# A change to a kernel

A Trainium2 kernel in raw Bass. Each change is traced through the code before it is run; then its result is given, and at the end why.

## The inputs

From the reference program:

~~~python
D_MODEL = 1024
BATCH = 1
SEQ = 1024
DEPTH = 4
DEC_BATCH = 8
DEC_SEQ = 1
PAST_LEN = 1024
PAGE_SIZE = 128
N_MIXERS = 3
N_LAYERS_A = (DEPTH + 2) // 3
N_LAYERS_B = (DEPTH + 1) // 3
N_LAYERS_C = DEPTH // 3
NORM_EPS = 1e-6
LN_EPS = 1e-5
A_EXPAND = 2
D_A = A_EXPAND * D_MODEL
CHUNK = 128
A_GROUPS = 4
HEAD_DIM = 64
N_HEADS = D_MODEL // HEAD_DIM
N_KV_HEADS = N_HEADS // 8
Q_PER_KV = N_HEADS // N_KV_HEADS
WINDOW = 128
ROPE_THETA = 10000.0
D_RNN = D_MODEL
C_BLOCKS = 4
C_BLOCK_W = D_RNN // C_BLOCKS
CONV_W = 4
LRU_C = 8.0
kernel_name = 'hybrid_gmlp_swa_rglru_decode_step'
~~~

The reference program's inputs, by name, type and shape:

~~~text
x_prompt: float32 [1, 1024, 1024]
x_sample: float32 [8, 1, 1024]
cache_b_k: float32 [1, 8, 128, 2, 64]
cache_b_v: float32 [1, 8, 128, 2, 64]
state_c_conv: float32 [1, 8, 3, 1024]
state_c_h: float32 [1, 8, 1024]
norm_pre: float32 [4, 1024]
norm_post: float32 [4, 1024]
a_w_in: float32 [2, 1024, 6144]
a_ln_g: float32 [2, 2048]
a_ln_b: float32 [2, 2048]
a_w_s: float32 [2, 4, 128, 128]
a_b_s: float32 [2, 4, 128]
a_w_out: float32 [2, 2048, 1024]
b_w_in: float32 [1, 1024, 2304]
b_sinks: float32 [1, 16]
b_w_out: float32 [1, 1024, 1024]
c_w_in: float32 [1, 1024, 2048]
c_conv_w: float32 [1, 4, 1024]
c_conv_b: float32 [1, 1024]
c_w_a: float32 [1, 4, 256, 256]
c_b_a: float32 [1, 1024]
c_w_x: float32 [1, 4, 256, 256]
c_b_x: float32 [1, 1024]
c_lam: float32 [1, 1024]
c_w_out: float32 [1, 1024, 1024]
~~~

## The kernel

This version passes the check below. Parts that the changes do not touch are left out, as marked.

~~~python
from contextlib import ExitStack
import numpy as np
import concourse.bass as bass
from concourse import mybir
F32 = mybir.dt.float32
F32R = mybir.dt.float32r
ALU = mybir.AluOpType
ACT = mybir.ActivationFunctionType
AX = mybir.AxisListType
P = 128
D = 1024
KT = D // P
# ... lines 13 to 22 left out
NBLK = T // WIN
# ... lines 24 to 46 left out
        at = self.unit, self.result, self.plain
# ... lines 48 to 53 left out
        self.sem, self.base = sem, base
    def at(self, n):
        return self.sem, n + self.base
# ... lines 57 to 75 left out
def build(nc, io):
    with ExitStack() as ctx:
# ... lines 78 to 85 left out
        def at(name, offset, shape, dtype=F32):
            size = 4
            for n in shape[1:]:
                size *= n
            assert offset + size <= END, (name, offset + size - END)
            return nc.alloc_sbuf_tensor_at(name, shape, dtype, offset=offset)
# ... lines 92 to 123 left out
        ps = ctx.enter_context(nc.psum_tensor("ps", [P, 8, 512], F32))
# ... lines 125 to 141 left out
        for i, kind in enumerate("abca"):
# ... lines 143 to 216 left out
            if kind == "b":
# ... lines 218 to 243 left out
                L.sm = at(n + "sm", o, [P, 4, 2]); o += 32
# ... lines 245 to 256 left out
                L.ss = at(n + "ss", rope_at + 2 * TILE + NS * 32 * 4, [P, 2, WIN + 1])
# ... lines 258 to 260 left out
                L.PV, L.Dy, L.Hh, L.Lo, L.zs, L.ssS, L.ssE = s("PV"), s("Dy"), s("Hh"), s("Lo"), s("zs"), s("ssS"), s("ssE")
                L.ssX, L.ssN, L.ssT, L.ssP, L.ssO, L.ssY = s("ssX"), s("ssN"), s("ssT"), s("ssP"), s("ssO"), s("ssY")
# ... lines 263 to 325 left out
        for L in layers:
# ... lines 327 to 391 left out
        STEPS = 4 * NBLK
# ... lines 393 to 403 left out
        def late_end(i):
            return [p for p in pieces_ended(step_pieces(i)) if p >= LATE]
# ... lines 406 to 416 left out
        def _(sp):
# ... lines 418 to 543 left out
            for L, prev in zip(layers, [None] + layers):
                while u < L.u1:
# ... lines 546 to 586 left out
                    if L.kind == "b" and u == L.u1 - KT + 2:
                        sp.wait_ge(*L.Hh.at(STEPS))
# ... lines 589 to 603 left out
        def _(pool):
            def normals(L):
                for i in range(STEPS):
# ... lines 607 to 621 left out
        def _(pe):
# ... lines 623 to 832 left out
                u, r = u + 3 * MA, r + A_PLAIN
                first = L.y_hi, Tiles([(L.y_lo, k) for k in range(KT)])
                pe.wait_ge(*L.comb.at(4 * A_PAIRS - 1))
                unit(ring(u), 0, u, r, *first, lambda k: L.y_low.at(k + 1))
                pe.wait_ge(*L.comb.at(4 * A_PAIRS))
                unit(ring(u + 1), 1, u + 1, r + 1, *first)
                turn(MA - 1)
                unit(ring(u + 2), 0, u + 2, r + 2, *first)
                mixing(MA - 1)
                unit(ring(u + 3), 1, u + 3, r + 3, *first)
                later_units(2, KT, u, r, *first)
                u, r = u + KT, r + KT
                second = (Tiles([(L.y_hi_x, k) if k < A_EARLY else (L.y_hi, k) for k in range(KT)]),
                          Tiles([(L.y_lo, KT + k) for k in range(KT)]))
                units(LAST, u, r, *second, lambda k: L.y_low.at(KT + k + 1))
                last_triple(L, *second)
            class Tiles:
                def __init__(self, places):
                    self.places = places
                def __getitem__(self, key):
                    a, k, c_ = key
                    t, m = self.places[k]
                    return t[a, m, c_]
            def layer_b(L):
                u, r = L.u0, L.r0
                pe.wait_ge(*L.vf_done.at(1))
                pe.wait_ge(*L.root.at(CH))
                for b in range(NBLK):
                    mm = nc.tensor.transpose(ps[:, 6 + b // 4, (b % 4) * P:(b % 4 + 1) * P],
                                             L.vf[:, b * P:(b + 1) * P], ident[:, :])
                mm.then_inc(L.v_tr.sem, 1)
                unit(ring(u + 4), 0, u + 4, r + 4, L.h_hi, L.h_lo)
                pe.wait_ge(*L.vtok_done.at(1))
                nc.tensor.transpose(ps[0:NS, 6, 0:P], L.vf[:, T:NT], ident[:, :]).then_inc(L.v_tr.sem, 1)
                unit(ring(u + 5), 1, u + 5, r + 5, L.h_hi, L.h_lo)
                def piece(p, first=0, end=KT):
                    w, ch = u + piece_unit(p), piece_part(p)
                    if ch == 0 and first == 0:
                        pe.wait_ge(w_lo_done, weighed(w))
                    if first == 0:
                        if p >= 2:
                            pe.wait_ge(*L.piece_read.at(p - 1))
                        else:
                            pe.wait_ge(evac[0], 3 * ((r + 6) // 2))
                    for k in range(first, end):
                        for t, (wt, mv) in enumerate(((w_hi, L.h_hi), (w_hi, L.h_lo), (w_lo, L.h_hi))):
                            mm = nc.tensor.matmul(ps[:, p % 2, 0:CW], wt[:, ring(w), k, :], mv[:, k, part(ch)],
                                                  start=(k == 0 and t == 0), stop=(k == KT - 1 and t == 2))
                    if end == KT:
                        mm.then_inc(result, 1)
                def scores(i):
                    qd, n = divmod(i, NBLK)
                    if n == 0:
                        pe.wait_ge(*L.rotated.at(2 * qd + 2))
                    if i == 0:
                        pe.wait_ge(*L.kset.at(1))
                        pe.wait_ge(evac[0], 3 * ((r + 6) // 2))
                        pe.wait_ge(evac[1], 3 * ((r + 6) // 2))
                    else:
                        pe.wait_ge(*L.B.at(i))
                    for t in range(2):
                        for half in range(2):
                            rows = slice(HD * half, HD * half + HD)
                            mm = nc.tensor.matmul(ps[:, 2 + half, t * 2 * WIN:(t + 1) * 2 * WIN],
                                                  L.q[rows, 2 * qd + t, n * WIN:(n + 1) * WIN],
                                                  L.kd[rows, qd // 2, n * WIN:(n + 2) * WIN], start=True, stop=True)
                    mm.then_inc(L.S.sem, 1)
                def turns(i):
                    pe.wait_ge(*L.C.at(i + 1))
                    if i:
                        pe.wait_ge(*L.PC.at(i))
                    for sb_ in range(2):
                        for h in range(4):
                            for half in range(2):
                                rows = slice(HD * half, HD * half + HD)
                                o = (4 * sb_ + h) * HD
                                mm = nc.tensor.transpose(ps[:, 4 + half, o:o + HD],
                                                         L.sc[rows, i % 2, h, sb_ * WIN:(sb_ + 1) * WIN], ident[rows, rows])
                    mm.then_inc(L.TP.sem, 1)
                def values(i):
                    qd, n = divmod(i, NBLK)
                    kv = qd // 2
                    pe.wait_ge(*L.PC.at(i + 1))
                    if i >= 2:
                        pe.wait_ge(*L.Dy.at(i - 1))
                    else:
                        pe.wait_ge(*L.vtok_done.at(2))
                    for sb_ in range(2):
                        for half in range(2):
                            mm = nc.tensor.matmul(ps[HD * half:HD * half + HD, 6, (i % 2) * 2 * WIN:(i % 2 + 1) * 2 * WIN],
                                                  L.vtok[:, n + sb_, HD * kv:HD * kv + HD],
                                                  L.pt[:, i % 2, sb_, half * 2 * WIN:(half + 1) * 2 * WIN],
                                                  start=(sb_ == 0), stop=(sb_ == 1))
                    mm.then_inc(L.PV.sem, 1)
                def out_part(j, ch, ks):
                    w, slot = u + 18 + j, j % 2
                    for k in ks:
                        for t, (wt, mv) in enumerate(((w_hi, L.y_hi), (w_hi, L.y_lo), (w_lo, L.y_hi))):
                            mm = nc.tensor.matmul(ps[:, 3 * slot + ch, 0:CW], wt[:, ring(w), k, :], mv[:, k, ch * CW:(ch + 1) * CW],
                                                  start=(k == 0 and t == 0), stop=(k == KT - 1 and t == 2))
                    return mm
                def sample_scores():
                    pe.wait_ge(*L.zs.at(1))
                    for b in range(NS):
                        j, g = divmod(b, 4)
                        mm = nc.tensor.matmul(ps[32 * g:32 * g + 32, 7, j * (WIN + 1):(j + 1) * (WIN + 1)],
                                              L.qz[:, b, :], L.kc[:, b, :], start=True, stop=True)
                    mm.then_inc(L.ssS.sem, 1)
                def sample_turns():
                    pe.wait_ge(*L.ssN.at(1))
                    for j in range(2):
                        nc.tensor.transpose(ps[:, 7, j * P:(j + 1) * P], L.ss[:, j, 0:WIN], ident[:, :])
                    nc.tensor.matmul(ps[0:NS, 7, 2 * P:2 * P + NH], L.last[:, :], L.sel[:, 0:NH], start=True, stop=True
                                     ).then_inc(L.ssT.sem, 1)
                def sample_values():
                    pe.wait_ge(*L.ssP.at(1))
                    o = 2 * P + NH
                    nc.tensor.matmul(ps[:, 7, o:o + P], L.v8[0:NS, :], L.zo[0:NS].rearrange("p a b -> p (a b)"),
                                     start=True, stop=False)
                    for b in range(NS):
                        j, g = divmod(b, 4)
                        mm = nc.tensor.matmul(ps[:, 7, o + b * NH:o + (b + 1) * NH], L.vc[:, b, :],
                                              L.pts[:, j, 32 * g:32 * g + NH], start=False, stop=(b == NS - 1))
                    mm.then_inc(L.ssO.sem, 1)
                for i in range(2):
                    piece(i)
                    scores(i)
                for i in range(STEPS):
                    now = step_pieces(i)
                    for p, first, end in now[:1]:
                        piece(p, first, end)
                    if i == 27:
                        pe.wait_ge(w_lo_done, weighed(u + 18))
                        pe.wait_ge(*L.piece_read.at(36))
                        pe.wait_ge(*L.Lo.at(19))
                        out_part(0, 0, range(0, 3))
                    if i == 28:
                        out_part(0, 0, range(3, 6))
                    if i == 29:
                        pe.wait_ge(*L.Lo.at(22))
                        out_part(0, 1, range(0, 3))
                    if i == 30:
                        out_part(0, 1, range(3, 6))
                    if i == STEPS - 1:
                        pe.wait_ge(w_lo_done, weighed(u + 19))
                        pe.wait_ge(*L.B.at(STEPS))
                        out_part(1, 0, range(0, 6))
                    if i:
                        values(i - 1)
                    for p, first, end in now[1:]:
# ... lines 983 to 991 stand in the diff
                        scores(i + 2)
                    turns(i)
                sample_values()
                pe.wait_ge(*L.Lo.at(30))
                out_part(0, 1, range(6, KT))
                values(STEPS - 1)
                out_part(1, 0, range(6, KT))
                pe.wait_ge(*L.PC.at(STEPS))
                out_part(1, 1, range(KT))
                pe.wait_ge(*L.Lo.at(STEPS))
                pe.wait_ge(*L.y_lo_done.at(1))
                for j in range(2):
                    out_part(j, 2, range(KT)).then_inc(result, 3)
                later_units(1, LAST, u + 18, r + 18, L.y_hi, L.y_lo)
                last_triple(L, L.y_hi, L.y_lo)
            def layer_c(L):
                u, r = L.u0, L.r0
                later_units(2, KT, u, r, L.h_hi, L.h_lo)
                def g_unit(m):
                    r_ = L.g_result(m)
                    u_ = u + KT + 3 * (m // 2) + 1 + m % 2
                    unit(ring(u_), r_ % 2, u_, r_, L.h_hi, L.h_lo)
                def gate_unit(n):
                    u_ = u + KT + 3 * n
                    first = L.gate_result(2 * n, 0)
                    pe.wait_ge(w_lo_done, weighed(u_))
                    pe.wait_ge(*L.xsplit.at(2 * n + 2))
                    for q in range(4):
                        slot = (first + q) % 2
                        pe.wait_ge(evac[slot], 3 * ((first + q) // 2))
                        for i in range(2):
                            for t, (wt, mv) in enumerate(((w_hi, L.xc_hi[:, i]), (w_hi, L.xc_lo[i]), (w_lo, L.xc_hi[:, i]))):
                                for ch in range(CH):
                                    mm = nc.tensor.matmul(ps[:, 3 * slot + ch, 0:CW], wt[:, ring(u_), 2 * q + i, :],
                                                          mv[:, ch * CW:(ch + 1) * CW],
                                                          start=(i == 0 and t == 0), stop=(i == 1 and t == 2))
                        mm.then_inc(result, 3)
                for n in range(4):
                    gate_unit(n)
                    g_unit(2 * n)
                    g_unit(2 * n + 1)
                units(LAST, u + KT + 12, r + KT + 24, L.y_hi, L.y_lo, lambda k: L.y_lo_done.at(k + 1))
                last_triple(L, L.y_hi, L.y_lo)
            pe.wait_ge(setup, 1)
            for L, prev in zip(layers, [None] + layers):
                first_pair(L, prev)
                if L.kind == "a":
                    layer_a(L)
                elif L.kind == "b":
                    layer_b(L)
                else:
                    layer_c(L)
            post(layers[-1], 2)
        @block.scalar
        def _(act):
            act.dma_start(g_pre[:], io["g_pre"]).then_inc(gains, 16)
            nc.scalar.preload_act_table_set("natural_log_exp_and_others")
            def w_high(u):
                if u < N_UNITS:
                    act.wait_ge(w_loaded[ring(u)], 16 * (ordinal[u] // W_RING + 1))
                    nc.scalar.activation(w_hi[:, ring(u)], w_raw[:, ring(u)], ACT.Copy).then_inc(w_hi_done, 1)
            def cross(prev, L):
                def out_squares(j, c):
                    slot = triple_slot(j)
                    if prev.kind == "a":
                        if j == 2:
                            act.wait_ge(result, triple_done(prev, j, c))
                            act.dma_start(x[:, 2:2 + A_EARLY, part(c)], prev.saved.rearrange("k p n -> p k n")[:, 2:2 + A_EARLY, part(c)]
                                          ).then_inc(x_own[c], 16)
                        act.wait_ge(*prev.acc_done.at(LAST + TRIPLE.index((j, c)) + 1))
                        src = prev.acc[:, LAST + j, part(c)]
                    else:
                        act.wait_ge(result, triple_done(prev, j, c))
                        src = ps[:, 3 * slot + c, 0:CW]
                    if j < 2 and (j, c) != (0, 0):
                        squares = [t for t in TRIPLE if t[0] < 2]
                        act.wait_ge(*summed(prev, *squares[squares.index((j, c)) - 1]))
                    nc.scalar.activation(rx[:, part(c)] if j == 2 else sq_own[:, :], src, ACT.Square).then_inc(prev.ysq_done.sem, 1)
                    gain = g_post[:, prev.i, LAST + j:LAST + j + 1]
                    if prev.kind == "a":
# ... lines 1072 to 1074 left out
                def inverse_root(c, sums, signal, copies=1):
                    nc.scalar.activation(rx[:, part(c)], sums, ACT.Ln, scale=1.0 / (copies * D), bias=eps[:, 0:1])
                    nc.scalar.drain()
                    nc.scalar.activation(rx[:, part(c)], rx[:, part(c)], ACT.Exp, scale=-0.5).then_inc(signal.sem, 1)
# ... lines 1079 to 1101 left out
                if prev is None:
# ... lines 1103 to 1110 left out
                    w_high(1)
                    tiles(0, range(4, KT))
                else:
# ... lines 1114 to 1116 left out
                    def next_weight(j):
                        if L is not None:
                            w_high(L.u0 + j)
                    w_high(prev.u1 - 1)
# ... lines 1121 to 1144 left out
                if L is not None:
# ... lines 1146 to 1149 left out
                    w_high(L.u0 + 2)
# ... lines 1151 to 1164 left out
                    w_high(L.u0 + 3)
# ... lines 1166 to 1168 left out
            def out_single(L, r):
                for m in range(LAST):
                    w_high(L.u1 - KT + m + 2)
# ... lines 1172 to 1176 left out
            def layer_a(L):
# ... lines 1178 to 1253 left out
                def inverse_deviation():
                    nc.scalar.preload_act_table_set("natural_log_exp_and_others")
                    for c in range(CH):
# ... lines 1257 to 1259 left out
                        nc.scalar.activation(L.rstd[:, part(c)], L.rstd[:, part(c)], ACT.Exp, scale=-0.5).then_inc(L.rstd_done.sem, 1)
# ... lines 1261 to 1277 left out
                w_high(L.u0 + 4)
# ... lines 1279 to 1282 left out
                w_high(L.u0 + 5)
# ... lines 1284 to 1296 left out
                for p in range(A_PAIRS):
                    m = p - V_PAIRS
                    for i in range(N_OPS):
# ... lines 1300 to 1333 left out
                        if p == A_PAIRS - 1 and i in (4, 5):
                            w_high(L.u0 + 3 * MA + i - 4)
# ... lines 1336 to 1340 left out
                def evacuate(m):
# ... lines 1342 to 1344 left out
                    w_high(L.u0 + 3 * MA + m + 2)
# ... lines 1346 to 1352 left out
                        for n in range(KT, KT + A_EARLY):
                            high_part(n)
                act.wait_ge(result, 3 * (r + KT))
                high_part(KT + A_EARLY)
                evacuate(KT - 1)
                for m in range(KT + A_EARLY + 1, MA):
                    high_part(m)
                act.dma_start(io["av"][L.j], v_new[:]).then_inc(L.vout.sem, 16)
                for m in range(LAST):
                    w_high(L.u1 - KT + m + 2)
                    act.wait_ge(*L.acc_done.at(m + 1))
                    act.wait_ge(*L.yssq_done.at(m)) if m else None
                    nc.scalar.activation(sqt[:], L.acc[:, m, :], ACT.Square).then_inc(L.ysq_done.sem, 1)
                    nc.scalar.activation(L.acc[:, m, :], L.acc[:, m, :], ACT.Copy, scale=g_post[:, L.i, m:m + 1])
                act.wait_ge(*L.vout.at(16))
            def layer_b(L):
                def swap(src):
                    for a in range(4):
                        b = a ^ 1
                        rows, other = slice(32 * a, 32 * a + 32), slice(32 * b, 32 * b + 32)
                        act.dma_start(L.sw[rows, :], src(other)).then_inc(L.sw_done.sem, 16)
                act.wait_ge(*L.in_done.at(1))
                swap(lambda rows: L.kf[rows, :])
                def q_swap(j, m):
                    act.wait_ge(*L.in_done.at(j + 1))
                    act.wait_ge(*L.rotated.at(m))
                    swap(lambda rows: L.q[rows, m, :])
                def silu(j, m):
                    act.wait_ge(*L.in_done.at(j + 1))
                    nc.scalar.activation(L.gate[:, m, :], L.gate[:, m, :], ACT.Silu).then_inc(L.act_done.sem, 1)
                def unit_end(j):
                    is_q, m = piece_tile(3 * (j - 6))
                    if not is_q and m % 2:
                        silu(j - 1, m - 1)
                        silu(j, m)
                    w_high(L.u0 + j + 2)
                w_high(L.u0 + 4)
                act.wait_ge(*L.k_rot.at(1))
                q_swap(2, 0)
                w_high(L.u0 + 5)
                for kv in range(2):
                    for half in range(2):
                        nc.scalar.activation(L.kd[64 * half:64 * half + 64, kv, P:P + NT], L.kf[64 * kv:64 * kv + 64, :], ACT.Copy)
                nc.scalar.drain().then_inc(L.kset.sem, 1)
                q_swap(3, 1)
                for m in range(2):
                    silu(4 + m, m)
                    w_high(L.u0 + 6 + m)
                def gate_tanh(p):
                    act.wait_ge(*L.piece_read.at(p + 1))
                    if p == LATE + 1:
                        act.wait_ge(*L.rotated.at(KT))
                    if p >= LATE + 2:
                        act.wait_ge(*L.gate_done.at(p - LATE - 1))
                    nc.scalar.activation(L.th[p % 2][:], L.gate[:, 6 + p % 2, part(piece_part(p))], ACT.Tanh).then_inc(L.gate_th.sem, 1)
                def exps(i):
                    p = i % 2
                    act.wait_ge(*L.B.at(i + 1))
                    for h in range(4):
                        nc.scalar.activation(L.sc[:, p, h, :], L.sc[:, p, h, :], ACT.Exp, scale=-1.0,
                                             bias=L.mx[:, p, 0, h:h + 1], accum_out=L.mx[:, p, 2, h:h + 1])
                    act.wait_ge(*L.sink_less.at(i + 1))
                    nc.scalar.activation(L.mx[:, p, 3, :], L.mx[:, p, 3, :], ACT.Exp)
                    nc.scalar.drain().then_inc(L.X.sem, 1)
                def copies(i):
                    act.wait_ge(*L.TP.at(i + 1))
                    if i >= 2:
                        act.wait_ge(*L.PV.at(i - 1))
                    nc.scalar.activation(L.pt[:, i % 2].rearrange("p s (h a n) -> p a (s h) n", a=2, n=HD),
                                         ps[:, 4:6, :].rearrange("p a (x n) -> p a x n", n=HD), ACT.Copy).then_inc(L.PC.sem, 1)
                def highs(i):
                    qd, n = divmod(i, NBLK)
                    cols = slice(n * WIN, (n + 1) * WIN)
                    act.wait_ge(*L.Dy.at(i + 1))
                    nc.scalar.activation(L.y_hi[:, 2 * qd:2 * qd + 2, cols], L.gate[:, 2 * qd:2 * qd + 2, cols], ACT.Copy
                                         ).then_inc(L.Hh.sem, 1)
                def ended(i):
                    for j in units_ended(i):
                        unit_end(j)
                    if i == 22:
# ... lines 1433 to 1438 stand in the diff
                    if i:
# ... lines 1440 to 1458 stand in the diff
                highs(STEPS - 1)
                act.wait_ge(consts, 16 * n_consts)
                nc.scalar.activation(layers[2].sp[:, 0], cvec[:, 7], ACT.Abs)
                nc.scalar.drain()
                nc.scalar.activation(layers[2].sp[:, 0], layers[2].sp[:, 0], ACT.Exp, scale=-1.0).then_inc(layers[2].sp_e.sem, 1)
                out_single(L, L.r0 + 2 * KT + 2)
            def layer_c(L):
                def y_high(m):
                    act.wait_ge(*L.y_done.at(m + 1))
                    nc.scalar.activation(L.y_hi[:, m, :], L.it[:, m % 2, :], ACT.Copy).then_inc(L.y_hi_done.sem, 1)
                def square_root(m):
                    nc.scalar.activation(L.rc[m % 2][:], L.rc[m % 2][:], ACT.Sqrt).then_inc(L.root2.sem, 1)
                def silu(m):
                    act.wait_ge(*L.in_done.at(m + 1))
                    nc.scalar.activation(L.gate[:, m, :], L.gate[:, m, :], ACT.Silu).then_inc(L.g_act.sem, 1)
                def conv_high(n):
                    act.wait_ge(*L.conv_done.at(2 * n + 2))
                    for t in range(2):
                        nc.scalar.activation(L.xc_hi[:, t, :], L.xc[:, 2 * n + t, :], ACT.Copy).then_inc(L.xh.sem, 1)
                def gate(m, q, dst, vec):
                    res = L.gate_result(m, q)
                    act.wait_ge(result, 3 * (res + 1))
                    nc.scalar.activation(chunks(dst[:, m % 2, :]), psum_result(res % 2), ACT.Sigmoid, bias=cvec[:, vec, m:m + 1])
                    nc.scalar.drain().then_inc(evac[res % 2], 3)
                for m in range(2, KT):
                    w_high(L.u0 + 2 + m)
                    if m == 4:
                        conv_high(0)
                nc.scalar.preload_act_table_set("sigmoid_and_others")
                act.wait_ge(*L.sp_done.at(1))
                def r_gate(m):
                    if m >= 2:
                        act.wait_ge(*L.used.at(m - 1))
                    gate(m, 0, L.rt, 5)
                def i_gate(m):
                    if m >= 2:
                        act.wait_ge(*L.y_lo_done.at(m - 1))
                    gate(m, 1, L.it, 6)
                    nc.scalar.drain().then_inc(L.sig.sem, 1)
                def tanh(m):
                    nc.scalar.activation(L.rc[m % 2][:], L.rt[:, m % 2, :], ACT.Tanh, scale=L.sp[:, 1, m:m + 1])
                def exp(m):
                    nc.scalar.activation(L.rt[:, m % 2, :], L.rt[:, m % 2, :], ACT.Exp, scale=L.sp[:, 2, m:m + 1])
                    nc.scalar.drain().then_inc(L.th.sem, 1)
                def multiplier(m):
                    act.wait_ge(*L.pm.at(m + 1))
                    square_root(m)
                def both(func, m):
                    func(m)
                    func(m + 1)
                for n in range(4):
                    m = 2 * n
                    if n:
                        silu(m - 1)
                    r_gate(m)
                    i_gate(m)
                    if n:
                        w_high(L.u0 + KT + 3 * n + 1)
                    r_gate(m + 1)
                    if n:
                        y_high(m - 1)
                    i_gate(m + 1)
                    w_high(L.u0 + KT + 3 * n + 2)
                    both(tanh, m)
                    both(exp, m)
                    if n < 3:
                        conv_high(n + 1)
                    both(multiplier, m)
                    w_high(L.u0 + KT + 3 * n + 3)
                    silu(m)
                    y_high(m)
                silu(KT - 1)
                y_high(KT - 1)
                w_high(L.u0 + KT + 13)
                out_single(L, L.r0 + KT + 24)
            for L, prev in zip(layers, [None] + layers):
                cross(prev, L)
                (layer_a if L.kind == "a" else layer_b if L.kind == "b" else layer_c)(L)
            cross(layers[-1], None)
        @block.vector
        def _(dve):
# ... lines 1540 to 1976 left out
            def layer_b(L):
# ... lines 1978 to 2045 left out
                def gate_silu(p):
                    dve.wait_ge(*L.gate_th.at(p - LATE + 1))
                    g = L.gate[:, 6 + p % 2, part(piece_part(p))]
                    V.scalar_tensor_tensor(g, L.th[p % 2][:], 1.0, g, ALU.add, ALU.mult).then_inc(L.gate_done.sem, 1)
                    V.drain()
# ... lines 2051 to 2059 left out
                                               L.mask[:, min(n, 1), :], -SCALE, L.minus_sink[:, 4 * qd + h:4 * qd + h + 1],
                                               ALU.add, ALU.min, L.mx[:, p, 0, h:h + 1])
                    V.drain().then_inc(L.B.sem, 1)
                    V.tensor_tensor(L.mx[:, p, 3, :], L.sink[:, 4 * qd:4 * qd + 4], L.mx[:, p, 0, :], ALU.add)
                    V.drain().then_inc(L.sink_less.sem, 1)
                def outputs(i):
                    qd, n = divmod(i, NBLK)
                    dve.wait_ge(*L.PV.at(i + 1))
                    if n == 0 and qd < 3:
                        dve.wait_ge(*L.act_done.at(2 * qd + 2))
                    g = L.gate[:, 2 * qd:2 * qd + 2, cols(n)]
                    V.tensor_tensor(g, ps[:, 6, (i % 2) * 2 * WIN:(i % 2 + 1) * 2 * WIN].rearrange("p (t n) -> p t n", t=2), g, ALU.mult
                                    ).then_inc(L.Dy.sem, 1)
                def lows(i):
                    qd, n = divmod(i, NBLK)
                    dve.wait_ge(*L.Hh.at(i + 1))
                    V.tensor_tensor(L.y_lo[:, 2 * qd:2 * qd + 2, cols(n)], L.gate[:, 2 * qd:2 * qd + 2, cols(n)],
                                    L.y_hi[:, 2 * qd:2 * qd + 2, cols(n)], ALU.subtract).then_inc(L.Lo.sem, 1)
                W1 = WIN + 1
                def sample_keys():
                    V.memset(L.qz[:], 0.0)
                    V.drain()
                    for kv in range(2):
                        for half in range(2):
                            V.tensor_copy(L.qz[HD * kv:HD * kv + HD, :, 8 * kv + half:8 * kv + 8:2],
                                          L.q[HD * half:HD * half + HD, 4 * kv:4 * kv + 4, T:NT].rearrange("p t b -> p b t"))
                    dve.wait_ge(*L.at_in.at(16 * 7))
                    for kv in range(2):
                        rows = slice(HD * kv, HD * kv + HD)
                        V.tensor_copy(L.kc[rows, :, WIN], L.kd[rows, kv, P + T:P + NT])
                    V.drain().then_inc(L.zs.sem, 1)
                def sample_maxima():
                    dve.wait_ge(*L.ssS.at(1))
                    V.tensor_scalar(L.ss[:], ps[:, 7, 0:2 * W1].rearrange("p (j n) -> p j n", j=2), SCALE, None, ALU.mult)
                    V.drain()
                    V.tensor_reduce(L.sm[:, 0], L.ss[:], AX.X, ALU.max)
                    V.drain()
                    V.tensor_tensor(L.sm[:, 0], L.sm[:, 0], L.sk[:], ALU.max)
                    V.drain()
                    V.tensor_tensor(L.ss[:], L.ss[:], L.sm[:, 0].rearrange("p (e o) -> p e o", o=1).to_broadcast([P, 2, W1]),
                                    ALU.subtract)
                    V.tensor_tensor(L.sm[:, 2], L.sk[:], L.sm[:, 0], ALU.subtract)
                    V.drain().then_inc(L.ssE.sem, 1)
                def sample_normals():
                    dve.wait_ge(*L.ssX.at(1))
                    V.tensor_reduce(L.sm[:, 1], L.ss[:], AX.X, ALU.add)
                    V.drain()
                    V.tensor_tensor(L.sm[:, 1], L.sm[:, 1], L.sm[:, 2], ALU.add)
                    V.drain()
                    V.reciprocal(L.sm[:, 3], L.sm[:, 1])
                    V.drain()
                    V.tensor_tensor(L.ss[:], L.ss[:], L.sm[:, 3].rearrange("p (e o) -> p e o", o=1).to_broadcast([P, 2, W1]),
                                    ALU.mult)
                    V.drain()
                    V.tensor_tensor(L.last[:].rearrange("p (j g) -> p j g", j=2),
                                    L.ss[:, :, WIN:W1].to_broadcast([P, 2, 4]),
                                    L.sel[:, NH:NH + 4].rearrange("p (o g) -> p o g", o=1).to_broadcast([P, 2, 4]), ALU.mult)
                    V.drain().then_inc(L.ssN.sem, 1)
                def sample_probs():
                    dve.wait_ge(*L.ssT.at(1))
                    V.tensor_copy(L.pts[:].rearrange("p j n -> p (j n)"), ps[:, 7, 0:2 * P])
                    V.tensor_tensor(L.zo[0:NS], ps[0:NS, 7, 2 * P:2 * P + NH].rearrange("p (o h) -> p o h", o=1).to_broadcast([NS, NS, NH]),
                                    L.dx[0:NS], ALU.mult)
                    V.drain().then_inc(L.ssP.sem, 1)
                def sample_outputs():
                    dve.wait_ge(*L.ssO.at(1))
                    o = 2 * P + NH
                    for kv in range(2):
                        src = ps[HD * kv:HD * kv + HD, 7, o:o + P].rearrange("p (b k t r) -> p k r t b", b=NS, k=2, t=4)
                        for half in range(2):
                            rows = slice(HD * half, HD * half + HD)
                            V.tensor_tensor(L.ys[rows, 4 * kv:4 * kv + 4, :], src[:, kv, half], L.gate[rows, 4 * kv:4 * kv + 4, T:NT],
                                            ALU.mult)
                    V.drain().then_inc(L.ssY.sem, 1)
                read_piece(0)
                dve.wait_ge(*L.at_in.at(16 * 5))
                V.tensor_scalar(L.minus_sink[:], L.sink[:], -1.0, None, ALU.mult)
                V.drain()
                maxima(0)
                to_rotate = []
# ... lines 2140 to 2145 stand in the diff
                    if i:
                        outputs(i - 1)
                    if i >= 2:
                        lows(i - 2)
                    for p in pieces_ended(now[1:]):
                        read_piece(p)
                    for j in units_ended(i - 1) if i else []:
                        w_low(L.u0 + j + 2)
                        is_q, m = piece_tile(3 * (j - 6))
                        if is_q:
                            to_rotate += [(m, ch) for ch in range(CH)]
# ... lines 2157 to 2164 stand in the diff
                        w_low(L.u0 + 19)
                    if i == 23:
# ... lines 2167 to 2175 stand in the diff
                outputs(STEPS - 1)
                dve.wait_ge(*L.ssH.at(1))
                V.tensor_tensor(L.y_lo[:, :, T:NT], L.ys[:], L.y_hi[:, :, T:NT], ALU.subtract).then_inc(L.y_lo_done.sem, 1)
                lows(STEPS - 1)
                yssq(L)
            def layer_c(L):
                r = L.r0
                for j in range(2):
                    V.memset(L.xr[j][:, 0:CONV - 1], 0.0)
                V.drain()
                dve.wait_ge(*L.c_in.at(32))
                def tap(t, m):
                    return col_of(cvec, t, m)
                def read_x(m):
                    read(L.xr[m % 2][:, CONV - 1:CONV - 1 + NT], m % 2, m + (r + 1))
                    w_low(L.u0 + 2 + m)
                def conv(m):
                    xr = L.xr[m % 2]
                    st = L.st[:, m]
                    V.tensor_copy(st[:, CONV - 1, :], xr[:, CONV - 1 + T:CONV - 1 + NT])
                    V.tensor_copy(tile_of(L.cp, m), xr[:, T:T + CONV - 1])
                    out = tile_of(L.xc, m)
                    V.tensor_scalar(out[:, 0:T], xr[:, 0:T], tap(0, m), tap(4, m), ALU.mult, ALU.add)
                    V.tensor_scalar(out[:, T:NT], st[:, 0, :], tap(0, m), tap(4, m), ALU.mult, ALU.add)
                    V.drain()
                    for t in range(1, CONV):
                        V.scalar_tensor_tensor(out[:, 0:T], xr[:, t:t + T], tap(t, m), out[:, 0:T], ALU.mult, ALU.add)
                        V.scalar_tensor_tensor(out[:, T:NT], st[:, t, :], tap(t, m), out[:, T:NT], ALU.mult, ALU.add)
                        V.drain()
                    V.drain().then_inc(L.conv_done.sem, 1)
                def decay(m):
                    rt, rc = L.rt[:, m % 2, :], L.rc[m % 2]
                    it = L.it[:, m % 2, :]
                    dve.wait_ge(*L.sig.at(m + 1))
                    V.tensor_tensor(it, it, L.xc[:, m, :], ALU.mult)
                    dve.wait_ge(*L.th.at(m + 1))
                    V.tensor_tensor(L.hs[:], rt, rt, ALU.mult)
                    V.drain()
                    V.scalar_tensor_tensor(rc[:], L.hs[:], 1.0, rc[:], ALU.add, ALU.mult)
                    V.drain().then_inc(L.pm.sem, 1)
                def recur(m):
                    rt, it, rc = L.rt[:, m % 2, :], L.it[:, m % 2, :], L.rc[m % 2]
                    dve.wait_ge(*L.root2.at(m + 1))
                    V.memset(rc[:, 0:1], 1.0)
                    V.drain()
                    V.tensor_tensor(it, it, rc[:], ALU.mult)
                    V.tensor_tensor(L.hs[:, T:NT], rt[:, T:NT], L.h0[:, m, :], ALU.mult)
                    V.drain()
                    V.tensor_tensor_scan(L.hs[:, 0:T], rt[:, 0:T], it[:, 0:T], 0.0, ALU.mult, ALU.add)
                    V.tensor_tensor(L.hs[:, T:NT], L.hs[:, T:NT], it[:, T:NT], ALU.add)
                    V.drain().then_inc(L.used.sem, 1)
                    V.tensor_copy(L.hp[:, m:m + 1], L.hs[:, T - 1:T])
                    V.tensor_copy(L.hn[:, m, :], L.hs[:, T:NT])
                def gated(m):
                    dve.wait_ge(*L.g_act.at(m + 1))
                    V.tensor_tensor(L.it[:, m % 2, :], L.hs[:], L.gate[:, m, :], ALU.mult)
                    V.drain().then_inc(L.y_done.sem, 1)
                def low(m):
                    dve.wait_ge(*L.y_hi_done.at(m + 1))
                    V.tensor_tensor(L.y_lo[:, m, :], L.it[:, m % 2, :], L.y_hi[:, m, :], ALU.subtract)
                    V.drain().then_inc(L.y_lo_done.sem, 1)
                def conv_low(n):
                    for t in range(2):
                        dve.wait_ge(*L.xh.at(2 * n + t + 1))
                        V.tensor_tensor(L.xc_lo[t][:], L.xc[:, 2 * n + t, :], L.xc_hi[:, t, :], ALU.subtract
                                        ).then_inc(L.xsplit.sem, 1)
                def read_g(m):
                    read(L.gate[:, m, :], m % 2, L.g_result(m) + 1)
                    V.drain().then_inc(L.in_done.sem, 1)
                for m in range(KT):
                    conv(m)
                    if m + 2 < KT:
                        read_x(m + 2)
                    if m == 2:
                        conv_low(0)
                for n in range(4):
                    m = 2 * n
                    if n:
                        read_g(m - 1)
                        low(m - 2)
# ... lines 2256 to 2386 left out
~~~

## The check

Each version is built for the chip and then run in the instruction-level simulator with its race detector on. The run must end, and the outputs must be finite and agree with the reference within bounds. A version can fail by a data race, a semaphore race, a deadlock, NaN or inf, wrong values, a read of memory that it has not written, or a refusal by the build. The simulator fills memory that was never written with NaN and refuses most reads of bytes that still belong to an earlier tile. The race detector takes semaphore waits and drains, with what follows from them, as order. Queue order serves between TensorE's matmuls and transposes, except in the row-tile case below; on another engine it does not order a compute instruction's write after an earlier compute instruction's read, whatever the distance. It also counts as data races, when nothing orders them, two engines on one PSUM bank and 32-partition quadrant, reads included; two matmuls from different row tiles of one tiling mode into one bank and quadrant; and two Pool instructions in which different Q7 cores both read or both write the same 16 partitions, the cores being counted from each operand's start partition. A wait on an engine's compute instruction covers its earlier compute instructions. Most reads of SBUF or PSUM bytes last written under another tensor's name are refused, padding included.

## Change 1, to the kernel above

~~~diff
--- before.py
+++ after.py
@@ -983,9 +983,8 @@
                         piece(p, first, end)
                     if i == 25:
                         sample_scores()
-                    if i == 30:
+                    if i == STEPS - 1:
                         sample_turns()
-                    if i == STEPS - 1:
                         pe.wait_ge(*L.Lo.at(27))
                         out_part(0, 0, range(6, KT))
                     if i + 2 < STEPS:
@@ -1433,6 +1432,13 @@
                         w_high(L.u0 + 18)
                     for p in late_end(i):
                         gate_tanh(p)
+                    if i == 27:
+                        w_high(L.u0 + 19)
+                    if i == 28:
+                        act.wait_ge(*L.ssE.at(1))
+                        nc.scalar.activation(L.ss[:], L.ss[:], ACT.Exp)
+                        nc.scalar.activation(L.sm[:, 2], L.sm[:, 2], ACT.Exp)
+                        nc.scalar.drain().then_inc(L.ssX.sem, 1)
                 AFTER_COPIES = 17
                 exps(0)
                 for i in range(STEPS):
@@ -1440,19 +1446,14 @@
                         copies(i - 1)
                     if i > AFTER_COPIES:
                         ended(i - 1)
+                        highs(i - 2)
                     if i + 1 < STEPS:
                         exps(i + 1)
-                    if i:
+                    if 0 < i < AFTER_COPIES:
                         highs(i - 1)
                     if i < AFTER_COPIES:
                         ended(i)
-                    if i == 27:
-                        w_high(L.u0 + 19)
-                    if i == 28:
-                        act.wait_ge(*L.ssE.at(1))
-                        nc.scalar.activation(L.ss[:], L.ss[:], ACT.Exp)
-                        nc.scalar.activation(L.sm[:, 2], L.sm[:, 2], ACT.Exp)
-                        nc.scalar.drain().then_inc(L.ssX.sem, 1)
+                highs(STEPS - 2)
                 copies(STEPS - 1)
                 act.wait_ge(*L.ssY.at(1))
                 nc.scalar.activation(L.y_hi[:, :, T:NT], L.ys[:], ACT.Copy).then_inc(L.ssH.sem, 1)
@@ -2140,6 +2141,8 @@
                 for i in range(STEPS):
                     if i + 1 < STEPS:
                         maxima(i + 1)
+                    for p in late_end(i - 1) if i else ():
+                        gate_silu(p)
                     now = step_pieces(i) if i else ((1, 0, KT),) + step_pieces(0)
                     for p in pieces_ended(now[:1]):
                         read_piece(p)
@@ -2157,8 +2160,6 @@
                     for m, ch in to_rotate[:2]:
                         rotate_part(m, ch)
                     to_rotate = to_rotate[2:]
-                    for p in late_end(i - 1) if i else ():
-                        gate_silu(p)
                     if i == 24:
                         w_low(L.u0 + 18)
                     if i == 28:
@@ -2167,9 +2168,9 @@
                         sample_keys()
                     if i == 27:
                         sample_maxima()
-                    if i == 29:
+                    if i == 30:
                         sample_normals()
-                    if i == 30:
+                    if i == 31:
                         sample_probs()
                 lows(STEPS - 2)
                 sample_outputs()
~~~

### Trace

1. The hunks in order:
- PE loop: `sample_turns()` moves from i == 30 to i == STEPS - 1, before `L.Lo.at(27)` and `out_part(0, 0, range(6, KT))`. It touches bank 7, `ssN` and `ssT`.
- ACT `ended`: gains `w_high(L.u0 + 19)` at argument 27 and the sample exponentials at argument 28 (`ss`, `sm`, `ssE`, `ssX`).
- ACT loop: those two blocks leave it; `highs` is re-placed (`Dy`, `Hh`, `y_hi`), with `highs(STEPS - 2)` after the loop.
- DVE loop: `gate_silu` moves up, behind `maxima(i + 1)` (`gate_th`, `gate_done`, `gate` tiles 6 and 7).
- DVE loop: `sample_normals` goes 29 to 30 and `sample_probs` 30 to 31.

2. Does every `highs` run exactly once and in order? `4 * NBLK` is 32, with T = 1024 and WIN = 128. Trips 1 to 16 run `highs(0)` to `highs(15)`. Trip 17 runs none, since both `0 < i < AFTER_COPIES` and `i > AFTER_COPIES` are false. Trip 18 runs `highs(16)` and trip 31 runs `highs(29)`. Then come `highs(30)` and the kept `highs(31)`. That is 32 increments in order, so `Hh.at(i + 1)` keeps its meaning.

3. Can the delayed `highs` block the pipeline? On ACT trip 20, `copies(19)` and `ended(19)` precede `highs(18)`, which waits Dy 19. DVE supplies it in `outputs(18)` on trip 19. DVE trip 20 then needs Hh 19 in `lows(18)`, from this same ACT trip. PE `values(19)` on trip 20 needs PC 20 from `copies(19)`, already behind. `exps(21)` needs B 21 + 1, that is `maxima(21)`, at the start of DVE trip 20. No edge returns.

4. Trip 17 is the seam. `lows(15)` on DVE trip 17 needs Hh 16, issued on ACT trip 16. DVE trip 18 needs Hh 17, issued on ACT trip 18 after `copies(17)`. `copies(17)` needs TP 18 from PE trip 17. PE there needs `values(16)` and `scores(19)`, with B 19 from DVE trip 17. These are all earlier, so the seam holds.

5. Weight unit 19: `w_high(L.u0 + 19)` now runs on ACT trip 28 after `copies(27)`. DVE `w_low(L.u0 + 19)` is on its trip 28, and PE asks `weighed(u + 19)` only on trip 31. `copies(27)` needs only PE trip 27. The next printed weight call is in `out_single`, after the loop, so the counted order stays.

6. The sample chain: `sample_keys` on DVE 23, `sample_scores` on PE 25, and `sample_maxima` on DVE 27 giving ssE. ACT trip 29 calls `ended(28)` and gives ssX. DVE 30 gives ssN and PE 31 gives ssT. DVE 31 gives ssP after `outputs(30)` and `lows(29)`. Those two need `values(30)`, ahead of `sample_turns` on PE, and `highs(29)` on ACT trip 31. `sample_values()` follows the PE loop. The chain is acyclic.

7. Bank 7: is the old reader finished before the transposes? `sample_maxima` reads it and drains into ssE; ssX and ssN follow, and PE waits `L.ssN.at(1)`. `sample_probs` reads after ssT, and `sample_values` writes after ssP. Parked `values` use bank 6, and `out_part(0, 0, ...)` uses bank 0. No pairing is open.

8. The tail: `lows(30)` needs Hh 31, now `highs(STEPS - 2)` before `copies(31)`. Its Dy 31 comes from DVE trip 31. `highs(30)` waits on nothing from PE's tail, so `lows(30)`, `sample_outputs`, ssY, ssH and then `highs(31)` proceed. PE's `Lo.at(30)` is met by `lows(29)`.

9. Can the moved `gate_silu` deadlock? `gate_tanh(LATE + 1)` waits `L.rotated.at(KT)`, and `rotate_part` now follows `gate_silu` in a DVE trip. If both fell on one trip, DVE would wait for ACT and ACT for DVE. `scores(24)` on PE trip 22 waits rotated 8, and `maxima(24)` is first in DVE trip 23, so rotation must finish by DVE trip 22. The cycle needs piece LATE + 1 to end at step 21 or earlier, while the last rotation is unfinished. `step_pieces` is left out. With 34 pieces spread at about four per three steps, ending near 25, pieces 29, 30 and 31 end near 20, 21 and 22. That puts `gate_silu(31)` at trip 23, one after rotation. This is an estimate.

10. Data under `gate_silu`: `gate_done` still guards the two `th` slots, `piece_read` precedes the tanh, and the drain precedes `outputs(24)` on trip 25. Moving it earlier only helps that reader. `highs` reads `gate` after Dy.

11. `ss` and `sm` change hands by ssE and ssX, with drains on both sides. The Trainium skill page on VectorE warns that its own DRAIN gap is no visibility fence; here explicit drains and semaphores do the work. `last` and `pts` are written later and read only behind ssN and ssP.

12. The forecast is a pass. The riskiest change is `gate_silu` ahead of `rotate_part`, closed as far as printed by rotated 8 being needed before `maxima(24)`; the hidden piece schedule leaves some risk of deadlock.

Verdict before the run: it passes the check (chance of passing: 80 in 100).

### Result

The version failed with a data race.

~~~text
PsumBankConflict: PSUM bank conflict (core 0): PE WRITE(ps) and the earlier DVE READ(ps) both use PSUM bank 6, partitions 0-31, and nothing orders them: the earlier instruction is DVE instruction #975 and engine PE is only synchronized with DVE instructions through #974.
Prior Instruction I-24277 : DVE TensorTensor wait:S[act_done]>=22 out=[dt.float32@l1_gate_131_set+4128:[[8256, 128], [1032, 2], [1, 128]]] in=[dt.float32@ps_set+3072:[[4096, 128], [1, 256]], dt.float32@l1_gate_131_set+4128:[[8256, 128], [1032, 2], [1, 128]]] op=AluOpType.mult  update:S[Dy]++1
Current Instruction I-9139 :  PE Matmult wait:S[Dy]>=16 out=[dt.float32@ps_set+3328:[[4096, 64], [1, 256]]] in=[dt.float32@l1_pt_160_set+1024:[[2048, 128], [1, 256]], dt.float32@l1_vtok_138_set+192:[[1152, 128], [1, 64]]] start_tensor_calc=True stop_tensor_calc=False tile_size=(128, 64) tile_position=(0, 0) 
~~~

## Trying a fix

The earlier DVE read, at `ps` 3072 with `gate` offset 4128 = 4 * 1032, is `outputs(16)`. The PE write at 3328, waiting Dy 16, is `values(17)`. They use different halves of bank 6, but the bank counts whole. `values(i)` waits `L.Dy.at(i - 1)`, which covers only `outputs(i - 2)`. Before the change, `highs(i - 1)`, with its wait for Dy i, preceded `copies(i)` on ACT, so `L.PC.at(i + 1)` supplied the missing order. The moved `highs(i - 2)` in trips from 18 puts `highs(16)` behind `copies(17)`, and likewise every later pair up to `values(31)`. `values(i)` therefore has to wait for Dy i itself. Doing so on PE mends every trip and keeps the new ACT order; moving `highs` back would undo it.

~~~diff
--- before.py
+++ after.py
@@ -914,6 +914,6 @@
                     kv = qd // 2
                     pe.wait_ge(*L.PC.at(i + 1))
-                    if i >= 2:
-                        pe.wait_ge(*L.Dy.at(i - 1))
+                    if i:
+                        pe.wait_ge(*L.Dy.at(i))
                     else:
                         pe.wait_ge(*L.vtok_done.at(2))
~~~

Each `values(i)` now follows `outputs(i - 1)`, so no two engines meet in bank 6. No cycle arises: `outputs(i - 1)` needs `values(i - 1)`, one PE trip earlier, and `values(31)` needs `outputs(30)` from DVE trip 31. `values(0)` still waits `vtok_done`, and later ones follow it in the queue. The remaining risk is the earlier `gate_silu` against rotation under the left-out piece schedule, or another order lost in a left-out line. Chance of passing: 85 in 100.

The patched version passed the check.

The run confirms the order that the wait for Dy i supplies on PE; the patched version was not run on a chip. The patch cures the fault and gives up only an overlap that bank 6 never allowed. One bound in the cause is false: "up to `values(31)`". `highs(STEPS - 2)` precedes `copies(STEPS - 1)`, so `values(30)` is the last bad one. The new wait is redundant for 1 to 16 and 31.

## Why change 1 failed

The deciding rule, in the check's text and the Trainium skill's PSUM page, is that two engines may not use one bank and quadrant when nothing orders them, whatever the columns. What protected these lines before was the ACT queue: `highs(i - 1)` stood before `copies(i)`. By that page an overlap on chip raises `PSUM_COLLISION` and mostly gives the reader wrong data. Whether the two overlap in time on a chip is not run.

The trace in hindsight. Step 7 went wrong. It set bank 6 aside with "Parked `values` use bank 6" and ended "No pairing is open", without pairing PE's writes there with DVE's reads in `outputs`. It paired reader with writer only for bank 7, the bank of the moved sample block.

Steps 2 to 4 had the facts: trip 17 runs no `highs`, and `highs(16)` comes on trip 18 after `copies(17)`. They asked only about counts and deadlock, so "the seam holds" is true of blocking and false of ordering.

Step 9's possible deadlock did not occur: the patched version passed and keeps the moved `gate_silu`. Its estimate of the piece schedule was never needed for this failure. Step 12 went wrong with step 7: it forecast a pass and called the `gate_silu` move the riskiest change, while the re-placed `highs` was the one that failed.

To carry over. When a change moves a wait past a signal on one engine, list what that signal used to imply for other engines. Then recheck the memory they share, PSUM by bank and quadrant, since alternating column halves of one bank do not separate two engines in one quadrant.
